# A change to a kernel

A Trainium2 kernel in raw Bass. Each change is traced through the code before it is run; then its result is given, and at the end why.

## The inputs

From the reference program:

~~~python
D_MODEL = 1024
BATCH = 1
SEQ = 256
DEPTH = 2
HEAD_DIM = 64
N_MIX_HEADS = D_MODEL // HEAD_DIM
CONV_WIDTH = D_MODEL // 4
CONV_GROUPS = CONV_WIDTH // HEAD_DIM
RET_HEADS = (N_MIX_HEADS - CONV_GROUPS) // 2
MOBA_HEADS = N_MIX_HEADS - CONV_GROUPS - RET_HEADS
RET_WIDTH = RET_HEADS * HEAD_DIM
MOBA_WIDTH = MOBA_HEADS * HEAD_DIM
IN_COLS = 4 * RET_WIDTH + 3 * MOBA_WIDTH + 3 * CONV_WIDTH
CONV_K = 3
RET_CHUNK = 128
MOBA_BLOCK = 256
MOBA_TOPK = 3
MOBA_Q_CHUNK = 16
REL_BUCKETS = 32
REL_MAX_DIST = 128
ROPE_BASE = 10000.0
D_FF = 256 * ((8 * D_MODEL // 3 + 255) // 256)
DN_ALPHA = (2.0 * DEPTH) ** 0.25
DN_BETA = (8.0 * DEPTH) ** -0.25
LN_EPS = 1e-5
F32 = jnp.float32
CTX_LEN = 256
GRID_W = 64
N_Q_HEADS = 8
N_KV_HEADS = 2
GQA_GROUP = N_Q_HEADS // N_KV_HEADS
Q_WIDTH = N_Q_HEADS * HEAD_DIM
KV_WIDTH = N_KV_HEADS * HEAD_DIM
CONV_WIDTH_2 = D_MODEL - Q_WIDTH
CONV_KERNEL = 31
IN_COLS_2 = Q_WIDTH + 2 * KV_WIDTH + 2 * CONV_WIDTH_2
Q_BLOCK = 128
def setup_inputs(seed=0):
    out = dict(first_inputs(seed))
    for name, value in second_inputs(seed + 1).items():
        if name != "x":
            out[name + "_2"] = value
    return out
def setup_inputs(seed=0):
    import zlib
    import numpy as np
    out = dict(_drawn_inputs(seed))
    spreads = {}
    factors = {'rel_bias': 3.522,
     'q_gain_2': 8.0,
     'k_gain_2': 8.0,
     'conv_b_2': 3.861,
     'ln_g_2': 4.602,
     'ln_b_2': 5.14,
     'beta_attn_2': 5.265,
     'beta_conv_2': 5.383,
     'final_g_2': 2.825}
    for name, (base, spread) in spreads.items():
        noise = np.random.default_rng([zlib.crc32(name.encode()), seed]).standard_normal(out[name].shape)
        drawn = base * np.exp(spread * noise) if base else spread * noise
        out[name] = __import__('jax').numpy.asarray(drawn.astype(out[name].dtype))
    for name, factor in factors.items():
        out[name] = (out[name] * factor).astype(out[name].dtype)
    return out
~~~

## The kernel

This version passes the check below. Parts that the changes do not touch are left out, as marked.

~~~python
from collections import namedtuple
from contextlib import ExitStack
import concourse.bass as bass
import numpy as np
from concourse import mybir
F32 = mybir.dt.float32
I32 = mybir.dt.int32
U32 = mybir.dt.uint32
ALU = mybir.AluOpType
ACT = mybir.ActivationFunctionType
AX = mybir.AxisListType.X
P = 128
D = 1024
S = 256
TT = S // P
DK = D // P
L = 2
HD = 64
RET_H, MOBA_H = 6, 6
RW, MW, CW1 = 384, 384, 256
QKV1 = 4 * RW + 3 * MW
FF = 2816
FT = FF // P
ALPHA = (2.0 * L) ** 0.25
LN_EPS = 1e-5
REL_BUCKETS, REL_MAX = 32, 128
MASKED = -1.0e30
QH, KVH = 8, 2
QW, KVW = QH * HD, KVH * HD
CW2, TAPS2 = 512, 31
HALO = TAPS2 // 2
QKV2 = QW + 2 * KVW
KV_WORDS = L * (KVH * S + S // P * KVW)
RMS_EPS = 1e-6
EH, EK, TOPK = 8, 128, 16
PICKS = EH * TOPK
WORDS = 6
N_EXP = EK * EK
LOW = -3.0e38
RING = 8
BESIDE = RING + TT
(SLOT_ROWS, SLOT_G, SLOT_PROJ, SLOT_KV, SLOT_W0B, SLOT_W1B, SLOT_W0A, SLOT_W1A,
 SLOT_W2A, SLOT_W2B, SLOT_W3A, SLOT_W3B) = range(12)
SLOT_FROM_TO = [(0, 72), (0, 76), (0, 76), (0, 76), (0, 256), (0, 256), (24, 256), (24, 256), (76, 256), (76, 256), (76, 256), (76, 256)]
SLOTS_OF_CHUNK = [(SLOT_W0A, SLOT_W0B), (SLOT_W1A,), (SLOT_W2A, SLOT_W2B), (SLOT_W3A, SLOT_W3B)]
PLACES = 8
Fetch = namedtuple("Fetch", ["slot", "place", "turn", "follows", "first"])
def ring_plan(n_rows):
    last, of_row, turns, in_place = [-1] * len(SLOT_FROM_TO), [], [0] * PLACES, [-1] * PLACES
    for n in range(n_rows):
        slot = min((i for i, (a, b) in enumerate(SLOT_FROM_TO) if a <= n < b), key=lambda i: (last[i], i))
        place = slot % PLACES
        of_row.append(Fetch(slot, place, turns[place], in_place[place], last[slot] < 0))
        last[slot] = in_place[place] = n
        turns[place] += 1
    return of_row, turns, last
ROW_AT, TURNS_TAKEN, LAST_USE = ring_plan(256)
NSCALE = 4
TAP_HEADS = 12
# ... lines 60 to 65 stand in the diff
WCOL = 4096
MODS_N, MODP, MODW = 6, 4, D // 4
MOD_SETUP, MOD_BESIDE = 2, 6
FRONT, SECOND, LOWER, UPPER, TAIL = range(5)
MOD_HOME = [FRONT, SECOND, SECOND, UPPER, LOWER, LOWER, TAIL, LOWER, UPPER, TAIL, LOWER, UPPER]
PAIRED_ROWS = [(0, 4, TOPK), (4, TOPK, 4)]
PAIRED = sum((a1 - a0) * nb for a0, a1, nb in PAIRED_ROWS)
C_ID, C_FLIP, C_IOTA = 0, P, 2 * P
C_COS1, C_SIN1 = C_IOTA + 16, C_IOTA + 16 + TT * 32
C_COS2, C_SIN2 = C_SIN1 + TT * 32, C_SIN1 + 2 * TT * 32
C_END = C_SIN2 + TT * 32
PER_LAYER = ("inputs_loaded rows_loaded late_rows_loaded stored groups_done dve_step silu_ready gates_loaded stat_ready "
             "root_ready norm_ready xT_ready cols_ready proj_ready conv_in_ready rot_ready qkT_ready max_ready probs_ready "
             "probsT_ready ret_ready conv_ready conv_read pad_ready diag_ready act_in_ready act_out_ready merged_ready "
             "catT_ready mix_read y_scale_ready y_read h_ready picksT_ready keysT_ready score_read up_read conv_done "
             "gelu_done hidden_ready picks_ready rows_used gelu_ready coef_ready weights_spread scaled_rows_used scale_ready "
             "h_copied sums_added down_read").split()
Signals = namedtuple("Signals", ["weights_loaded", *PER_LAYER])
class Groups:
    def __init__(self):
        self.n, self.at = 0, {}
    def mark(self, *name):
        self.n += 1
        self.at[name] = self.n
        return 1
    def of(self, *name):
        return self.at[name]
class Banks:
    def __init__(self, pe, banks):
        self.pe, self.banks, self.i, self.read_out = pe, banks, 0, {}
    def take(self, sem, value):
        b = self.banks[self.i % len(self.banks)]
        self.i += 1
        self.hold(b, sem, value)
        return b
    def in_turn(self):
        n = len(self.banks)
        return [self.banks[(self.i + j) % n] for j in range(n)]
    def leave_out(self, b):
        self.banks, self.i = [x for x in self.in_turn() if x != b], 0
    def put_back(self, b):
        self.banks, self.i = [b] + self.in_turn(), 0
    def hold(self, b, sem, value):
        if b in self.read_out:
            self.pe.wait_ge(*self.read_out[b])
        self.read_out[b] = (sem, value)
class Count:
    def __init__(self):
        self.n, self.reg, self.per = 0, 0, 0
    def next(self, step=1):
        self.n += step
        return self.value()
    def value(self):
        return self.n if self.per == 0 else self.n + self.reg * self.per
# ... lines 120 to 125 left out
def program(nc, A, out):
    with ExitStack() as ctx:
# ... lines 128 to 150 left out
        left_used = sem("left_used")
        beside_used = sem("beside_used")
# ... lines 153 to 160 left out
        layers = [layer_signals(l) for l in range(L)]
# ... lines 162 to 177 left out
        X = sbuf("X", [P, TT, D])
# ... lines 179 to 181 left out
        ROWS = sbuf("ROWS", [P, RING, D])
        H = sbuf("H", [P, TT, D])
# ... lines 184 to 192 left out
        XF = X[:].rearrange("p t d -> p (t d)")
        MODB = XF[0:1, 0:D]
        MODS = XF[:, D:D + 2 * MODW].rearrange("p (i n) -> p i n", i=2)
        COEF = sbuf("COEF", [P, TT, PICKS])
        BASE = sbuf("BASE", [P, 1])
        IDXV = [COEF[:, 1, :].bitcast(I32), sbuf("IDXV", [P, PICKS], I32)[:]]
# ... lines 199 to 219 left out
        def transposes(pe, s, banks, groups, name, src, n_k, sem_, base, width=P):
# ... lines 221 to 277 left out
        def beside_slot(l, n):
            i = (l * 2 * PICKS + n) % BESIDE
            return ROWS[:, i, :] if i < RING else ACC[:, i - RING, :]
# ... lines 281 to 283 left out
        def left_slot(i):
            return i if i < RING else 2 + (i - RING) % (RING - 2)
        def left_in(engine, i):
            slot = left_slot(i)
            beside = (L * 2 * PICKS - LEFT - 1 - slot) // BESIDE + 1
            engine.wait_ge(row_landed[slot], 16 * (beside + (1 if i < RING else 2 + (i - RING) // (RING - 2))))
        def left_fetch(i):
            m = PICKS - LEFT + i
            nc.gpsimd.indirect_dma_start(
                ROWS[:, left_slot(i), :], None, one_by_one, bass.IndirectOffsetOnAxis(IDXV[L - 1][:, m:m + 1], 0),
            ).then_inc(row_landed[left_slot(i)], 16)
# ... lines 295 to 357 left out
        def stream_buffers(ph, latent):
# ... lines 359 to 378 left out
            AR = ROWS[:].rearrange("p k d -> p (k d)")
# ... lines 380 to 427 left out
        def stream_pe_in(pe, s, banks, groups, B, beside=None, first=0, turned=0):
# ... lines 429 to 539 left out
        def peer_pe(pe, s, banks, groups, B, heads, first=0):
            def turn_h(t):
                pe.wait_ge(s.h_ready, t + 1)
                for j in range(2):
                    b = banks.take(s.xT_ready, 4 + t * 2 + j + 1)
                    for k in range(4):
                        o = (4 * j + k) * P
                        ins = nc.tensor.transpose(PS[:, b, k * P:(k + 1) * P], H[:, t, o:o + P], ident)
# ... lines 548 to 580 left out
        def latent_mixer_pe(pe, s, banks, groups, B, first):
# ... lines 582 to 677 left out
            for b in (2, 3):
                groups.at["left", b] = banks.read_out[b]
# ... lines 680 to 707 left out
        def stream_sp(sp, s, groups, B, l, who, beside=None, first=0, left=False, before=None):
# ... lines 709 to 722 left out
            else:
                before()
                gates()
                if left:
                    sp.wait_ge(left_used, LEFT)
                    sp.dma_start(cs_dram[L - 1], H[:, 0, :]).then_inc(s.stored, 16)
# ... lines 729 to 756 left out
        def stream_act_in(act, s, groups, B, nk, beside=None, left=False, turned=0, rooted=0):
# ... lines 758 to 764 left out
            for j in range(8):
# ... lines 766 to 768 left out
                if left and j == 0:
                    act.wait_ge(left_used, 2)
# ... lines 771 to 782 left out
        def context_mixer_act(act, s, groups, B, beside):
# ... lines 784 to 819 left out
            for t in range(TT):
                for c in range(2):
                    b = bank("y", c, t)
                    nc.scalar.activation(H[:, t, c * 512:(c + 1) * 512], PS[:, b, :], ACT.Copy, scale=ri[:, 0, t:t + 1]).then_inc(s.y_read, 1)
# ... lines 824 to 863 left out
        def latent_mixer_act(act, s, groups, B, left):
# ... lines 865 to 910 left out
            if left:
                act.wait_ge(s.stored, 16)
            for c in range(2):
                b = bank("product", "O", 0, c)
                nc.scalar.activation(H[:, 0, c * 512:(c + 1) * 512], PS[:, b, :], ACT.Copy, scale=ri[:, 0, 0:1]).then_inc(s.y_read, 1)
# ... lines 916 to 922 left out
            for b in (2, 3):
                act.wait_ge(*groups.at["left", b])
# ... lines 925 to 927 left out
            for c in range(2):
                b = bank("product", "Y", 1, c)
                nc.scalar.copy(H[:, 1, c * 512:(c + 1) * 512], PS[:, b, :]).then_inc(s.y_read, 1)
# ... lines 931 to 949 left out
        def copy_h(s, t):
            nc.scalar.copy(h_of(t), H[:, t, :]).then_inc(s.h_copied, 1)
        def softmax_act(act, s, B, t, h0, h1, searched):
            act.wait_ge(s.act_in_ready, searched)
            e = B["EI"][:, 2 + t, h0 * TOPK:h1 * TOPK]
            nc.scalar.activation(e, e, ACT.Exp).then_inc(s.act_out_ready, 1)
        def diag(k):
            side = (CT if k < 16 else XT)[:].rearrange("p k s -> p (k s)")
            return side[:, (k % 16) * P:(k % 16 + 1) * P]
        def stream_pool(pool, s, groups, B, left=False):
            if left:
                for i in range(LEFT):
                    if i >= RING:
                        pool.wait_ge(left_used, i - RING + 3)
                    else:
                        last = L * 2 * PICKS - LEFT - 1
                        pool.wait_ge(beside_used, last - (last - left_slot(i)) % BESIDE + 1)
                    left_fetch(i)
            pool.wait_ge(s.cols_ready, 1)
            for k in range(TAPS2):
                if k in (0, 16):
                    pool.wait_ge(s.groups_done, groups.of(*{0: ("xT", TT - 1, 1), 16: ("u", 7)}[k]))
                nc.gpsimd.tensor_scalar(diag(k), ident, B["COLC"][:, 3, k:k + 1], None, ALU.mult).then_inc(s.diag_ready, 1)
        def norm_steps(dve, s, link):
            cur = {"stat": 0}
            def statistic(ins):
                ins.then_inc(s.stat_ready, 1)
                cur["stat"] += 1
            def inverse(i, n):
                dve.wait_ge(s.root_ready, i + 1)
                link(nc.vector.reciprocal(ri[:, i % 2, 0:n], rt[:, i % 2, 0:n]))
                return ri[:, i % 2]
            def inverse_root(n, ins):
                statistic(ins)
                return inverse(cur["stat"] - 1, n)
            def sum_squares(src, width, n=TT):
                i = cur["stat"] % 2
                for t in range(n):
                    ins = nc.vector.tensor_tensor_reduce(PROD[:, 0:width], src(t), src(t), 1.0, 0.0, ALU.mult,
                                                         ALU.add, st[:, i, t:t + 1])
                    if t < n - 1:
                        link(ins)
                return ins
            return statistic, inverse, inverse_root, sum_squares
        def stream_dve_stat(dve, norms, SRC, t):
            statistic, _, _, sum_squares = norms
            statistic(sum_squares(lambda _: SRC[:, t, :], D, 1))
        def stream_dve_norm(dve, s, norms, B, SRC, t):
            r = norms[1](t, 1)
            nc.vector.tensor_scalar(CT_tok(B)[:, t, :], SRC[:, t, :], r[:, 0:1], None, ALU.mult).then_inc(s.norm_ready, 1)
        def stream_dve_cols(dve, s, groups, B):
            dve.wait_ge(s.groups_done, groups.of("cols"))
            b = groups.at["cols", "bank"]
            nc.vector.tensor_copy(B["MODC"][:, 0:8], PS[:, b, 136:144])
            nc.vector.tensor_scalar(B["MODC"][:, 8:16], PS[:, b, 144:152], 1.0, None, ALU.add)
            nc.vector.tensor_copy(B["COLC"][:].rearrange("p j n -> p (j n)"), PS[:, b, 0:136]).then_inc(s.cols_ready, 1)
        def stream_dve_head(dve, s, norms, groups, B, SRC, t):
            stream_dve_stat(dve, norms, SRC, t)
# ... lines 1008 to 1028 stand in the diff
            link(nc.vector.memset(B["PAD"][:, :, HALO + S:S + 2 * HALO], 0.0))
            dve.wait_ge(s.proj_ready, 4)
            q = B["PROJ"][:, :, 0:640].rearrange("p t (h d) -> p t h d", h=10)
            sq = B["QR"][:, :, 0:640].rearrange("p t (h d) -> p t h d", h=10)
            link(nc.vector.tensor_tensor(sq, q, q, ALU.mult))
            r = inverse_root(TT * 10, nc.vector.tensor_reduce(st[:, 0, :].rearrange("p (t h) -> p t h", t=TT), sq, AX, ALU.add))
            link(nc.vector.tensor_tensor(q, q, r[:, 0:TT * 10].rearrange("p (t h o) -> p t h o", t=TT, o=1).to_broadcast([P, TT, 10, HD]), ALU.mult))
            for i, (a, b) in enumerate(((0, 8), (8, 10))):
                gain = GAIN[:, i:i + 1, :].rearrange("p (t h) d -> p t h d", t=1)
                ins = nc.vector.tensor_tensor(q[:, :, a:b, :], q[:, :, a:b, :], gain.to_broadcast([P, TT, b - a, HD]), ALU.mult)
            link(ins)
            kdst = B["QR"][:, :, QW:].rearrange("p t (h c d) -> p t h c d", h=KVH, c=2)
            if latent:
                cos, sin = angles(C_COS2), angles(C_SIN2)
                for a, b in ((0, 8), (8, 10)):
                    src = B["PROJ"][:, :, a * HD:b * HD].rearrange("p t (h d) -> p t h d", h=b - a)
                    q1, q2 = src[:, :, :, 0:32], src[:, :, :, 32:64]
                    n = b - a
                    t1 = B["T1"][:, :, 0:n * 32].rearrange("p t (h d) -> p t h d", h=n)
                    t2 = B["T2"][:, :, 0:n * 32].rearrange("p t (h d) -> p t h d", h=n)
                    cb, sb_ = cos.to_broadcast([P, TT, n, 32]), sin.to_broadcast([P, TT, n, 32])
                    for half, (f1, f2, op) in enumerate(((cb, sb_, ALU.subtract), (sb_, cb, ALU.add))):
                        nc.vector.tensor_tensor(t1, q1, f1, ALU.mult)
                        link(nc.vector.tensor_tensor(t2, q2, f2, ALU.mult))
                        if a == 0:
                            dst = [B["QR"][:, :, 0:QW].rearrange("p t (h d) -> p t h d", h=n)[:, :, :, half * 32:half * 32 + 32]]
                        else:
                            dst = [kdst[:, :, :, c, half * 32:half * 32 + 32] for c in range(2)]
                        for d in dst:
                            ins = nc.vector.tensor_tensor(d, t1, t2, op)
                        link(ins)
            else:
                nc.vector.tensor_copy(B["QR"][:, :, 0:QW], B["PROJ"][:, :, 0:QW])
                for c in range(2):
                    ins = nc.vector.tensor_copy(kdst[:, :, :, c, :], B["PROJ"][:, :, QW:QW + KVW].rearrange("p t (h d) -> p t h d", h=KVH))
                link(ins)
            v0 = TT if latent else 0
            link(nc.vector.tensor_copy(B["V"][:, v0:v0 + TT, :], B["PROJ"][:, :, QW + KVW:QKV2]))
            if latent:
                for h in range(KVH):
                    nc.vector.tensor_copy(B["KT"][:, h, 0:S], B["KTC"][:].rearrange("p l h s -> p (l h) s")[:, bass.ds(l * KVH + h, 1), :].rearrange("p o s -> p (o s)"))
                link(nc.vector.tensor_copy(B["V"][:, 0:TT, :], B["VC"][:].rearrange("p l t n -> p l (t n)")[:, bass.ds(l, 1), :].rearrange("p o n -> p (o n)").rearrange("p (t n) -> p t n", t=TT)))
            dve.sem_inc(s.rot_ready, 1)
            nk = 2 * S if latent else S
            dve.wait_ge(s.conv_in_ready, 8)
            nc.vector.tensor_tensor(B["PAD"][:, :, HALO:HALO + S], B["U"][:, 0:4, :], B["U"][:, 4:8, :], ALU.mult).then_inc(s.pad_ready, 1)
            dve.wait_ge(s.pad_ready, 1)
        def taps_for(s, link, B):
            def tap_step(k):
                for j in range(3):
                    tap = B["COLC"][:, j, k:k + 1]
                    if k == 0:
                        ins = nc.vector.tensor_scalar(B["U"][:, j, :], B["PAD"][:, j, 0:S], tap, B["COLC"][:, j, TAPS2:TAPS2 + 1], ALU.mult, ALU.add)
                    else:
                        ins = nc.vector.scalar_tensor_tensor(B["U"][:, j, :], B["PAD"][:, j, k:k + S], tap, B["U"][:, j, :], ALU.mult, ALU.add)
# ... lines 1084 to 1088 left out
        def context_mixer_dve(dve, s, link, norms, groups, B, SRC):
            statistic, inverse, inverse_root, sum_squares = norms
# ... lines 1091 to 1134 left out
            for t in range(TT):
                dve.wait_ge(s.y_read, 2 * t + 2)
                for c in range(2):
                    dve.wait_ge(s.groups_done, groups.of("mix", c, t))
                    cols = slice(c * 512, (c + 1) * 512)
                    nc.vector.scalar_tensor_tensor(H[:, t, cols], PS[:, groups.at["mix", c, t, "bank"], :], o_scale[:, t:t + 1],
                                                   H[:, t, cols], ALU.mult, ALU.add).then_inc(s.mix_read, 1)
                dve.wait_ge(s.mix_read, 2 * t + 2)
                link(nc.vector.tensor_tensor(H[:, t, :], H[:, t, :], B["ROW"][0], ALU.mult))
                nc.vector.tensor_tensor(SRC[:, t, :], SRC[:, t, :], H[:, t, :], ALU.add).then_inc(s.merged_ready, 1)
                dve.wait_ge(s.merged_ready, 2 + t)
                r = inverse_root(1, sum_squares(lambda _: SRC[:, t, :], D, 1))
                link(nc.vector.scalar_tensor_tensor(H[:, t, :], SRC[:, t, :], r[:, 0:1], B["ROW"][2], ALU.mult, ALU.mult))
                nc.vector.tensor_tensor(H[:, t, :], H[:, t, :], B["ROW"][1], ALU.add).then_inc(s.h_ready, 1)
        def latent_mixer_dve(dve, s, link, norms, groups, B, SRC):
            statistic, inverse, _, _ = norms
# ... lines 1151 to 1176 left out
            def add_product(name, t, c, scale):
# ... lines 1178 to 1180 left out
                nc.vector.scalar_tensor_tensor(H[:, t, cols], PS[:, groups.at["product", name, t, c, "bank"], :], scale,
                                               H[:, t, cols], ALU.mult, ALU.add).then_inc(s.mix_read, 1)
            def onto_x(t):
                nc.vector.tensor_tensor(SRC[:, t, :], SRC[:, t, :], H[:, t, :], ALU.add).then_inc(s.merged_ready, 1)
                dve.wait_ge(s.merged_ready, 2 * t + 2)
            def scaled_h(t, i):
                r = inverse(i, 1)
                link(nc.vector.scalar_tensor_tensor(H[:, t, :], SRC[:, t, :], r[:, 0:1], B["ROW"][2], ALU.mult, ALU.mult))
            def shifted_h(t):
                nc.vector.tensor_tensor(H[:, t, :], H[:, t, :], B["ROW"][1], ALU.add).then_inc(s.h_ready, 1)
# ... lines 1191 to 1212 left out
            link(nc.vector.tensor_tensor(H[:, 0, :], H[:, 0, :], B["ROW"][0], ALU.mult))
            onto_x(0)
            statistic(squares(SRC[:, 0, :], 5, 0))
# ... lines 1216 to 1226 left out
            def second_gate():
                dve.wait_ge(s.mix_read, 4)
                link(nc.vector.scalar_tensor_tensor(H[:, 1, :], H[:, 1, :], ri[:, 0, 1:2], B["ROW"][0], ALU.mult, ALU.mult))
            def second_x():
                onto_x(1)
                statistic(squares(SRC[:, 1, :], 7, 0))
# ... lines 1233 to 1355 left out
        with ExitStack() as ph:
# ... lines 1357 to 1359 left out
            AR = ROWS[:].rearrange("p k d -> p (k d)")
            ACCF, HF = (x[:].rearrange("p t d -> p (t d)") for x in (ACC, H))
# ... lines 1362 to 1489 left out
            def context_sp(sp):
# ... lines 1491 to 1526 left out
                sp.dma_start(X[:], x_dram).then_inc(x_loaded, 16)
# ... lines 1528 to 1566 left out
            def context_dve(dve):
# ... lines 1568 to 1572 left out
                norms = norm_steps(dve, s, link)
                for t in range(TT):
                    stream_dve_stat(dve, norms, CX, t)
                    dve.wait_ge(s.stat_ready, t + 1)
                for t in range(TT):
                    stream_dve_norm(dve, s, norms, BC, CX, t)
                context_dve_cols(dve)
                dve.wait_ge(layers[0].stored, 16)
                stream_dve_in(dve, s, link, norms, groups, BC, CX, 0, False, 0, turned=TT)
                context_mixer_dve(dve, s, link, norms, groups, BC, CX)
# ... lines 1583 to 1593 left out
        with ExitStack() as ph:
# ... lines 1595 to 1640 left out
            def first_pe(pe):
                for l in range(L):
# ... lines 1643 to 1655 left out
                    for i, (c, t) in enumerate(PROJ_ORDER):
                        n = PROJ_CH[c][1]
                        if i in TURNS:
# ... lines 1659 to 1661 left out
                            for j in range(2):
                                b = banks.take(s.xT_ready, u * 2 + j + 1)
                                for k in range(4):
                                    o = (4 * j + k) * P
                                    ins = nc.tensor.transpose(PS[:, b, k * P:(k + 1) * P], X[:, u, o:o + P], ident)
# ... lines 1667 to 1752 left out
                    for t in range(TT):
                        pe.wait_ge(s.h_ready, t + 1)
                        for j in range(2):
                            b = banks.take(s.xT_ready, 4 + t * 2 + j + 1)
                            for k in range(4):
                                o = (4 * j + k) * P
                                ins = nc.tensor.transpose(PS[:, b, k * P:(k + 1) * P], X[:, t, o:o + P], ident)
                            ins.then_inc(s.groups_done, groups.mark("x1T", t, j))
                            groups.at["x1T", t, j, "bank"] = b
                        if t == 1:
                            pe.wait_ge(beside_used, 2 * PICKS * l + EARLY + TURNED + (RET_H + MOBA_H) * PER_HEAD + LATE)
                        for n in range(2):
                            nc.tensor.matmul(PS[:, 4 + 2 * t + n, :], ALPHAI[:], X[:, t, n * 512:(n + 1) * 512], start=True,
# ... lines 1766 to 1795 left out
            def first_sp(sp):
                for l in range(L):
# ... lines 1798 to 1856 left out
                    if l == 0:
                        sp.wait_ge(beside_used, 2 * PICKS)
                        sp.dma_start(cs_dram[l], PROD[:]).then_inc(s.stored, 16)
            def first_act(act):
# ... lines 1861 to 1868 left out
                def h_in_psum(l):
                    if l:
                        act.wait_ge(layers[l - 1].down_read, 2 * TT)
                    nc.scalar.copy(PS[:, 6:8, :].rearrange("p n d -> p (n d)"), H[:, l, :]).then_inc(layers[l].h_copied, 1)
                for l in range(L):
# ... lines 1874 to 1925 left out
                    for i in range(PAIRS):
                        if i == len(DOTS) - 1:
                            act.wait_ge(beside_used, 2 * PICKS * l + PICKS)
# ... lines 1929 to 1937 left out
            def first_dve(dve):
# ... lines 1939 to 1941 left out
                for l in range(L):
# ... lines 1943 to 1949 left out
                    def dots(n, h):
                        for m in range(taken["dots"], taken["dots"] + n):
                            beside_in(dve, l, m)
                            nc.vector.tensor_tensor_reduce(beside_slot(l, m), beside_slot(l, m), h, 1.0, 0.0, ALU.mult, ALU.add,
                                                           DOT[:, 0, m:m + 1]).then_inc(beside_used, 1)
                        taken["dots"] += n
                    def sums(n):
                        for m in range(taken["sums"], taken["sums"] + n):
                            slot, coef, total = beside_slot(l, PICKS + m), COEF[:, 0, m:m + 1], H[:, 0, :] if l else PROD[:]
                            beside_in(dve, l, PICKS + m)
                            if m == 0:
                                nc.vector.tensor_scalar(total, slot, coef, None, ALU.mult).then_inc(beside_used, 1)
                            else:
                                dve.wait_ge(beside_used, 2 * PICKS * l + PICKS + m)
                                nc.vector.scalar_tensor_tensor(total, slot, coef, total, ALU.mult, ALU.add).then_inc(beside_used, 1)
# ... lines 1965 to 2046 left out
                    def norm(t, halves, i, rows):
# ... lines 2048 to 2051 left out
                        dve.wait_ge(s.root_ready, i + 1)
                        link(nc.vector.reciprocal(ri[:, i % 2, 0:1], rt[:, i % 2, 0:1]))
                        for n in range(2):
                            ins = nc.vector.tensor_scalar(X[:, t, n * 512:(n + 1) * 512], halves(n), BN[:, t, 12:13],
                                                          ri[:, i % 2, 0:1], ALU.subtract, ALU.mult)
                        ins.then_inc(s.down_read, 1)
                        dve.wait_ge(s.down_read, i)
                        link(nc.vector.tensor_tensor(X[:, t, :], X[:, t, :], PROJ[:, 0, rows:rows + D], ALU.mult))
                        nc.vector.tensor_tensor(X[:, t, :], X[:, t, :], PROJ[:, 1, rows:rows + D], ALU.add).then_inc(s.h_ready, 1)
                    dve.wait_ge(s.late_rows_loaded, 32)
                    for t in range(TT):
                        for c in range(2):
                            dve.wait_ge(s.groups_done, groups.of("mix", c, t))
                            cols = slice(c * 512, (c + 1) * 512)
                            nc.vector.scalar_tensor_tensor(X[:, t, cols], X[:, t, cols], ALPHA, PS[:, groups.at["mix", c, t, "bank"], :],
                                                           ALU.mult, ALU.add).then_inc(s.mix_read, 1)
                        dve.wait_ge(s.mix_read, 2 * t + 2)
                        norm(t, lambda n: X[:, t, n * 512:(n + 1) * 512], 1 + t, 0)
                    dve.wait_ge(s.catT_ready, 4)
                    nc.vector.memset(APAD[:, :, :, 0:2], 0.0).then_inc(s.conv_done, 1)
                    def rows_beside(i):
                        if i < len(DOTS):
                            dots(DOTS[i], H[:, l, :])
                        else:
                            if i == len(DOTS):
                                dve.wait_ge(s.gelu_ready, 1)
                                link(nc.vector.tensor_tensor(COEF[:, 0, :], DOT[:, 0, :], WGT[:, l, :], ALU.mult))
                            sums(SUMS[l][i - len(DOTS)])
                    rows_beside(0)
                    def hidden(i, r):
                        dve.wait_ge(s.up_read, i + 1)
                        for k in range(3):
                            for j in range(2):
                                c = 2 * i + k * FT + j
                                tap = COLS[:, c:c + 1]
                                if k == 0:
                                    ins = nc.vector.tensor_scalar(HC[:, r, j, :], APAD[:, r, j, 0:S], tap, None, ALU.mult)
                                else:
                                    ins = nc.vector.scalar_tensor_tensor(HC[:, r, j, :], APAD[:, r, j, k:k + S], tap, HC[:, r, j, :], ALU.mult, ALU.add)
                            if k < 2:
                                link(ins)
                        ins.then_inc(s.conv_done, 1)
                        if i < PAIRS - 1:
                            rows_beside(1 + i)
                        dve.wait_ge(s.gelu_done, i + 1)
                        dve.wait_ge(s.groups_done, groups.of("up", i, 1))
                        if i >= 2:
                            dve.wait_ge(s.groups_done, groups.of("down", i - 2))
                        nc.vector.tensor_tensor(HG[r], HC[:, r], PS[:, 2 * r + 1, :].rearrange("p (j s) -> p j s", j=2), ALU.mult
                                                ).then_inc(s.hidden_ready, 1)
                    for i in range(PAIRS):
                        hidden(i, i % 2)
                    sums(BEHIND)
                    dve.wait_ge(s.rows_loaded, 32)
# ... lines 2106 to 2111 stand in the diff
                            dve.wait_ge(cleared, 2)
                            columns(l + 1)
                        if l + 1 == L:
                            latent_dve_head(dve, t)
            def first_pool(pool):
                for l in range(L):
                    fetches = 2 * PICKS - (LEFT if l else 0)
                    for n in range(fetches):
                        if l == 0 and n == 2:
                            pool.wait_ge(raw_loaded, 16 * 2)
                            pool.wait_ge(layers[1].groups_done, of_context.of("mod", L * MODS_N - 1))
                            clear_layer(pool, 0)
                        if l == 0 and n in (0, 2):
                            pool.wait_ge(layers[1].picks_ready, 1 + n // 2)
                        if l == 0 and n == RING:
                            pool.wait_ge(layers[1].groups_done, of_context.of("mod", 9))
                        if n == PICKS + 40:
                            pool.wait_ge(layers[l].groups_done, of_first[l].of("mix", 1, TT - 1))
                            if l:
                                pool.wait_ge(layers[0].stored, 16)
                            clear_layer(pool, 1 - l)
                        if l * 2 * PICKS + n >= BESIDE:
                            pool.wait_ge(beside_used, l * 2 * PICKS + n - BESIDE + 1)
                        index = IDX[:, l, :] if n < PICKS else IDXV[l]
                        nc.gpsimd.indirect_dma_start(
                            beside_slot(l, n), None, one_by_one, bass.IndirectOffsetOnAxis(index[:, n % PICKS:n % PICKS + 1], 0),
                        ).then_inc(row_landed[(l * 2 * PICKS + n) % BESIDE], 16)
        AR = ROWS[:].rearrange("p k d -> p (k d)")
        KX = AR[:, 0:2 * D].rearrange("p (t d) -> p t d", t=TT)
        KS = AR[:, 2 * D:4 * D].rearrange("p (t d) -> p t d", t=TT)
        KGATE = AR[:, 4 * D:5 * D]
        KVS = AR[:, 5 * D:5 * D + TT * 2 * KVW].rearrange("p (t n) -> p t n", t=TT)
        KD = AR[:, 6 * D:6 * D + TT * 2 * KVW].rearrange("p (t h c d) -> p t h c d", t=TT, h=KVH, c=2)
        KW = CT
        def keys_pe_cols(pe, s, banks, groups, B):
            pe.wait_ge(keys_loaded, 16 * 6)
            b = banks.take(s.cols_ready, 2)
            nc.tensor.transpose(PS[:, b, 0:16], MODR, ident[0:16, 0:16]).then_inc(s.groups_done, groups.mark("kcols"))
            groups.at["kcols", "bank"] = b
        def keys_pe_rows(pe, s, banks, groups):
            pe.wait_ge(s.norm_ready, 2 * TT)
            transposes(pe, s, banks, groups, "kxT", lambda t, k: KS[:, t, k * P:(k + 1) * P], DK, s.xT_ready, 8)
        def keys_pe_proj(pe, s, banks, groups):
            pe.wait_ge(s.xT_ready, 12)
            for t in range(TT):
                b = banks.take(s.proj_ready, 4 + t + 1)
                matmul_rows(pe, b, (0, 2 * KVW), lambda k: XT[:, k, t * P:(t + 1) * P], lambda k: KW[:, k, :], DK).then_inc(
                    s.groups_done, groups.mark("kproj", t))
                groups.at["kproj", t, "bank"] = b
        def keys_pe_turn(pe, s, banks, groups):
            pe.wait_ge(s.rot_ready, 2)
            transposes(pe, s, banks, groups, "kT", lambda t, k: KD[:, t, k].rearrange("p c d -> p (c d)"), KVH, s.qkT_ready, 3)
        def keys_sp(sp, s, B):
            sp.wait_ge(s.picks_ready, TT * EH)
# ... lines 2166 to 2228 left out
        with ExitStack() as ph:
# ... lines 2230 to 2232 left out
            of_layer = [Groups() for _ in range(L)]
            def latent_pe(pe):
                for l in range(L):
                    s, groups = layers[l], of_layer[l]
# ... lines 2237 to 2249 left out
                    for n in range(TT * PICKS):
# ... lines 2251 to 2266 left out
                        if l + 1 < L and n == NEXT_COLS:
# ... lines 2268 to 2270 left out
                            stream_pe_cols(pe, layers[l + 1], ahead, of_layer[l + 1], 2 + l)
                        if l + 1 < L and n == NEXT_TURN:
                            stream_pe_turn(pe, layers[l + 1], ahead, of_layer[l + 1], B, 0)
# ... lines 2274 to 2281 left out
            def latent_sp(sp):
                for l in range(L):
                    s, groups = layers[l], of_layer[l]
                    def before():
                        if l == 0:
                            sp.wait_ge(beside_used, L * 2 * PICKS - LEFT)
# ... lines 2288 to 2290 left out
                    stream_sp(sp, s, groups, B, l, 0, first=1, left=l == 0, before=before)
# ... lines 2292 to 2303 left out
                for t in range(TT):
                    sp.wait_ge(final_ready, t + 1)
                    sp.dma_start(out_dram[:, t, :], X[:, t, :]).then_inc(out_stored, 16)
                sp.wait_ge(out_stored, 16 * TT)
            def latent_act_head(act):
                act.wait_ge(cleared, 3)
                stream_act_head(act, layers[0], of_layer[0], B, 0)
            def latent_act(act):
                for l in range(L):
                    s, groups = layers[l], of_layer[l]
                    stream_act_in(act, s, groups, B, 2 * S, left=l == 0, turned=1)
                    later = latent_mixer_act(act, s, groups, B, l == 0)
                    def softmax(k):
                        t, h0, h1 = FOUND[k]
                        softmax_act(act, s, B, t, h0, h1, TT + t * EH + h1)
                    softmax(0)
                    for n in range(TT * PICKS):
                        t, m = divmod(n, PICKS)
                        if n in later:
                            later[n]()
                        if l == 0 and n == KEYS_ROOT7:
                            root(act, s, TT, 8, 1.0 / D, 1)
                        if l == 0 and n == KEYS_ROWS:
                            keys_act_rows(act, s, groups, B)
                        if l == 0 and n == KEYS_PROJ:
                            keys_act_proj(act, s, groups)
                        if l == 0 and n == KEYS_ROOT8:
                            root(act, s, TT * KVH, 9, 1.0 / HD, 1)
                        if l == 0 and n == KEYS_TURN:
                            keys_act_turn(act, s, groups, B)
                        if l + 1 == L and n == FINAL_ROOT:
                            root(act, s, 1, 8, 1.0 / D, 1)
                        if l + 1 < L and n == NEXT_ROOT:
                            act.wait_ge(cleared, 4)
                            root(act, layers[l + 1], 1, 0, 1.0 / D, 1)
                        if l + 1 < L and n == NEXT_COLUMNS:
                            stream_act_turn(act, layers[l + 1], of_layer[l + 1], B, 0)
                        if n in SOFTMAX_AT:
                            softmax(SOFTMAX_AT[n])
                        one = slice(m, m + 1)
                        act.wait_ge(s.rows_used, n + 1)
                        nc.scalar.activation(DOT[:, t, one], DOT[:, t, one], ACT.Gelu).then_inc(s.gelu_ready, 1)
                        act.wait_ge(s.weights_spread, group_of(n) + 1)
                        act.wait_ge(s.gelu_ready, n + 1)
                        nc.scalar.activation(COEF[:, t, one], DOT[:, t, one], ACT.Copy, scale=WGT[:, t, one]).then_inc(s.coef_ready, 1)
                        if n >= NSCALE:
                            act.wait_ge(s.scaled_rows_used, n - NSCALE + 1)
                        act.wait_ge(s.coef_ready, n + 1)
                        nc.scalar.activation(SCALE[:, n % NSCALE, :], ident, ACT.Copy, scale=COEF[:, t, one]).then_inc(s.scale_ready, 1)
                root(act, layers[L - 1], 1, 9, 1.0 / D, 1)
            links, norms = [], []
            def latent_dve_head(dve, t):
                if t == 0:
                    dve.wait_ge(cleared, 3)
# ... lines 2358 to 2364 stand in the diff
                    if t == 0:
                        dve.wait_ge(final_loaded, 16)
                    nc.vector.scalar_tensor_tensor(X[:, t, :], X[:, t, :], r[:, 0:1], FG[:], ALU.mult, ALU.mult).then_inc(final_ready, 1)
                for l in range(L):
                    s, groups, link = layers[l], of_layer[l], links[l]
                    statistic, inverse = norms[l][0:2]
                    stream_dve_in(dve, s, link, norms[l], groups, B, X, l, True, 1 + l, left=l == 0, turned=TT - l)
                    within, later = latent_mixer_dve(dve, s, link, norms[l], groups, B, X)
                    search_keys, search_pairs, softmax_tail = search_for(dve, s, link, B, HEADS2, True, TT)
                    def search(head, step):
                        t, h = divmod(head, EH)
                        (search_keys, search_pairs)[step](t, h, h + 1)
                    def onto_stream(t):
                        dve.wait_ge(s.rows_loaded, 16)
                        sums = PS[:, SUMS2[t]:SUMS2[t] + 2, :].rearrange("p n d -> p (n d)")
                        dve.wait_ge(s.scaled_rows_used, (t + 1) * PICKS)
                        link(nc.vector.tensor_tensor(ACC[:, t, :], sums, B["ROW"][2], ALU.mult))
                        nc.vector.tensor_tensor(X[:, t, :], X[:, t, :], ACC[:, t, :], ALU.add).then_inc(s.sums_added, 1)
                        dve.wait_ge(s.sums_added, t + 1)
                    search(0, 0)
                    within["key"]()
                    search(0, 1)
                    for n in range(TT * PICKS):
                        t, m = divmod(n, PICKS)
                        if m == 0:
                            dve.wait_ge(s.h_copied, t + 1)
                        pair_in(dve, l, n)
                        nc.vector.tensor_tensor_reduce(u_of(n), u_of(n), h_of(t), 1.0, 0.0, ALU.mult, ALU.add, DOT[:, t, m:m + 1]
                                                       ).then_inc(s.rows_used, 1)
                        if n in later:
                            later[n]()
                        if n in SPREAD_AT:
                            softmax_tail(*FOUND[SPREAD_AT[n]], SPREAD_AT[n])
                        if n in SEARCH_AT:
                            search(*SEARCH_AT[n])
                        if n == PICKS + 6:
                            onto_stream(0)
                        if l == 0 and n in KEYS_STEP:
                            keys_dve(dve, s, link, groups, B, statistic, inverse, KEYS_STEP[n])
                        if l + 1 == L and n == FINAL_STAT:
                            stream_dve_stat(dve, norms[l], X, 0)
                        if l + 1 == L and n == FINAL_NORM:
                            final(0)
                        if l + 1 < L and n == NEXT_STAT:
                            dve.wait_ge(cleared, 4)
                            stream_dve_stat(dve, norms[l + 1], X, 0)
                        if l + 1 < L and n == NEXT_NORM:
                            stream_dve_norm(dve, layers[l + 1], norms[l + 1], B, X, 0)
                        if l + 1 < L and n == NEXT_READ:
                            stream_dve_cols(dve, layers[l + 1], of_layer[l + 1], B)
                    onto_stream(1)
                    if l + 1 < L:
                        nc.vector.tensor_scalar(BASE[:], BASE[:], float(N_EXP), None, ALU.add)
                stream_dve_stat(dve, norms[L - 1], X, 1)
                final(1)
            def latent_pool(pool):
                for l in range(L):
                    s, groups = layers[l], of_layer[l]
                    stream_pool(pool, s, groups, B, left=l == 0)
# ... lines 2424 to 2540 left out
~~~

## The check

Each version is built for the chip and then run in the instruction-level simulator with its race detector on. The run must end, and the outputs must be finite and agree with the reference within bounds. A version can fail by a data race, a semaphore race, a deadlock, NaN or inf, wrong values, a read of memory that it has not written, or a refusal by the build. The simulator fills memory that was never written with NaN and refuses most reads of bytes that still belong to an earlier tile. The race detector takes semaphore waits and drains, with what follows from them, as order. Queue order serves between TensorE's matmuls and transposes, except in the row-tile case below; on another engine it does not order a compute instruction's write after an earlier compute instruction's read, whatever the distance. It also counts as data races, when nothing orders them, two engines on one PSUM bank and 32-partition quadrant, reads included; two matmuls from different row tiles of one tiling mode into one bank and quadrant; and two Pool instructions in which different Q7 cores both read or both write the same 16 partitions, the cores being counted from each operand's start partition. A wait on an engine's compute instruction covers its earlier compute instructions. Most reads of SBUF or PSUM bytes last written under another tensor's name are refused, padding included.

## Change 1, to the kernel above

~~~diff
--- before.py
+++ after.py
@@ -60,6 +60,7 @@
 def taps_at(i):
     return range(TAPS2 * i // TAP_HEADS, TAPS2 * (i + 1) // TAP_HEADS)
 LEFT = 26
+LEFT_FIRST, LEFT_SECOND = 5, 8
 FOUND = [(0, 0, 1), (0, 1, 2)] + [(t, 2 * q, 2 * q + 2) for t in range(TT) for q in range(4) if t + q]
 UPS = 3
 WS = 4
@@ -1008,21 +1009,20 @@
             if t == 0:
                 stream_dve_cols(dve, s, groups, B)
             stream_dve_norm(dve, s, norms, B, SRC, t)
+        def left_sums(dve, i0, i1):
+            for i in range(i0, i1):
+                m = PICKS - LEFT + i
+                left_in(dve, i)
+                dve.wait_ge(*((left_used, i) if i else (beside_used, L * 2 * PICKS - LEFT)))
+                nc.vector.scalar_tensor_tensor(H[:, 0, :], ROWS[:, left_slot(i), :], COEF[:, 0, m:m + 1], H[:, 0, :], ALU.mult, ALU.add
+                                               ).then_inc(left_used, 1)
         def stream_dve_in(dve, s, link, norms, groups, B, SRC, l, latent, stage, left=False, turned=0):
             statistic, inverse, inverse_root, sum_squares = norms
-            def left_sums():
-                for i in range(LEFT):
-                    m = PICKS - LEFT + i
-                    left_in(dve, i)
-                    if i:
-                        dve.wait_ge(left_used, i)
-                    nc.vector.scalar_tensor_tensor(H[:, 0, :], ROWS[:, left_slot(i), :], COEF[:, 0, m:m + 1], H[:, 0, :], ALU.mult, ALU.add
-                                                   ).then_inc(left_used, 1)
             for t in range(TT):
                 if t >= turned:
                     stream_dve_head(dve, s, norms, groups, B, SRC, t)
             if left:
-                left_sums()
+                left_sums(dve, LEFT_SECOND, LEFT)
             dve.wait_ge(gains_loaded, 16 * 4 * (stage + 1))
             link(nc.vector.tensor_scalar(GAIN[:, 0, :], GAIN[:, 0, :], HD ** -0.5, None, ALU.mult))
             nc.vector.memset(B["PAD"][:, :, 0:HALO], 0.0)
@@ -2106,6 +2106,8 @@
                     for t in range(TT):
                         if t:
                             sums(PICKS - (LEFT if l else 0) - taken["sums"])
+                            if l:
+                                left_sums(dve, 0, LEFT_FIRST)
                         dve.wait_ge(s.groups_done, groups.of(*(("down_first",), ("down", PAIRS - 1))[t]))
                         norm(t, lambda n: PS[:, 4 + 2 * t + n, :], 3 + t, D)
                         if t == 0 and l + 1 < L:
@@ -2358,7 +2360,12 @@
                     links.extend(dve_chain(dve, s) for s in layers)
                     norms.extend(norm_steps(dve, s, link) for s, link in zip(layers, links))
                 dve.wait_ge(layers[1].h_ready, TT + t + 1)
-                stream_dve_head(dve, layers[0], norms[0], of_layer[0], B, X, t)
+                stream_dve_stat(dve, norms[0], X, t)
+                if t == 0:
+                    stream_dve_cols(dve, layers[0], of_layer[0], B)
+                else:
+                    left_sums(dve, LEFT_FIRST, LEFT_SECOND)
+                stream_dve_norm(dve, layers[0], norms[0], B, X, t)
             def latent_dve(dve):
                 def final(t):
                     r = norms[L - 1][1](8 + t, 1)
~~~

### Trace

1. Hunks in order.
   - Hunk 1 adds `LEFT_FIRST, LEFT_SECOND = 5, 8`, two Python constants.
   - Hunk 2 lifts `left_sums` to program level with a range `i0, i1`. Its wait at i = 0 becomes `beside_used` at `L * 2 * PICKS - LEFT`. `stream_dve_in` now runs 8 to 26. Touched: ROWS slots, COEF[:, 0], H[:, 0, :], `row_landed`, `left_used`.
   - Hunk 3 runs rows 0 to 5 in `first_dve`, layer 1, t = 1, after the last `sums` and before the wait for the last "down" group.
   - Hunk 4 opens `stream_dve_head` in `latent_dve_head` and puts rows 5 to 8 between statistic and norm of t = 1.

2. Ranges. 0..4, 5..7 and 8..25 are 26 rows, each once and in Vector program order. `latent_dve` passes `left=l == 0` and `turned=TT - l`, so `stream_dve_in` runs no head at l = 0 and goes straight to row 8. The context call has `left` False. In hunk 3 `if l:` admits only layer 1, and `if t:` only t = 1. The names used (`left_in`, `left_slot`, ROWS, COEF, H) all belong to the enclosing program scope. The order of DVE work is what moved; the set of rows did not.

3. Is the running total ready at row 0? In layer 1 `sums` targets `H[:, 0, :]`. PICKS = 8 * 16 = 128. The call just before is `sums(PICKS - (LEFT if l else 0) - taken["sums"])`, so it stops at m = 102. `beside_used` then stands at 256 + 128 + 102 = 486. The new wait asks for 512 - 26 = 486: the last `sums` instruction itself. The Trainium skill's Vector page warns that a same-engine read after write is unsafe without a semaphore, and this wait supplies one. Row 5 waits for `left_used` 5 and row 8 for 8, so both seams between ranges are ordered likewise.

4. Coefficients. Row i takes m = 102 + i, so 102 to 127. `rows_beside` writes the whole of `COEF[:, 0, :]` through `link` before the sums of that layer. The latent ScalarE step that rewrites COEF from DOT comes after `s.rows_used`, which DVE increments only in `latent_dve`. COEF[:, 1, :] aliases IDXV[0], while the left fetches index with `IDXV[L - 1]`, a separate tensor. Nothing overlaps.

5. Do rows 0 to 7 reach their slots without needing a later DVE instruction? `stream_pool` issues i < 8 after `last - (last - left_slot(i)) % BESIDE + 1` with last = 485. Slot 0 gives 481, slot 5 gives 486, slot 6 gives 477, slot 7 gives 478. All are at most 486, reached before `left_sums(dve, 0, LEFT_FIRST)`. So the first eight fetches need nothing from `left_used`. The DVE count wanted for slot 0 is 485 // 10 + 1 = 49 earlier landings, so 16 * 50; slot 7 has 478 // 10 + 1 = 48, so 16 * 49. One further fetch per slot meets it.

6. Can Pool be held before those fetches? `first_pool` ends with fetch n = 229 of layer 1, which waits for `beside_used` 256 + 229 - 10 + 1 = 476. Its `clear_layer` at n = 168 waits for a layer 1 "mix" group and `layers[0].stored`, both earlier than these sums. `latent_pool` starts with `stream_pool`, whose left loop comes first, before `cols_ready`. The composition of the phases per engine is in omitted lines. However, `latent_dve_head`, already called inside `first_dve`, waits for latent "cols" and root signals, so the printed code treats the phases as chained engine streams with `cleared` between them. No printed wait closes a cycle.

7. Reuse of slots. Fetch 8 goes to slot 2 and waits for `left_used` 3, that is rows 0, 1 and 2. Fetch 13 goes to slot 7 and waits for 8, given by `latent_dve_head`. Fetch 14 goes to slot 2 and waits for 9, row 8 done. Fetch 25 goes to slot 2 + 17 % 6 = 7 and waits for 20, row 19 done (slot 2 + 11 % 6 = 7). DVE row 8 waits on slot 2 for 16 * (49 + 2). Row 7, in the head, needs no refill at all. The split at 8 = RING therefore blocks on no refetch.

8. Early release of slots 0 and 1. ScalarE has `act.wait_ge(left_used, 2)` at `j == 0`. Formerly this also implied that both latent heads had finished; now the count 2 is reached before the second. Does that write rely on the lost order? The loop has eight steps, and B["U"] is read as 8 blocks of S, 2048 floats, just two ROWS slots. Each block spans 256 tokens; the lines that issue its matmuls are left out, but Pool's `("u", 7)` and `("xT", TT - 1, 1)` marks place these groups after the turn of both token tiles. The second turn needs `norm_ready` from t = 1, which now comes after row 7. The bytes themselves are last read by rows 0 and 1, and refills use slots 2 to 7 only. The wait for 2 still covers the old data.

9. H[:, 0, :] at its new, earlier time. `h_in_psum(l)` reads H[:, l, :], so layer 1 reads H[:, 1, :]; `dots` does the same. H[:, 0, :] was already being written by `sums` in layer 1. SP reads it only after `left_used` reaches LEFT, and ScalarE overwrites it only after `s.stored` 16. No second user enters the earlier interval.

10. Neighbours inside `latent_dve_head`. The replacement keeps stat, cols for t = 0, then norm. For t = 1, `stream_dve_stat` writes PROD and `st`, and the three left rows touch neither. `norms[0]` was filled at t = 0, and `inverse(1, 1)` still waits for `root_ready` 2. The left rows increment only `left_used`, so `stat_ready` and `dve_step` counts stay as they were. The delayed wait for the "down" group in `first_dve` also delays `norm(1)`, but the "down" group itself needs nothing that DVE gives after row 0. PSUM banks are held a little longer, without a new access.

11. Legality. The moved instruction is the same `scalar_tensor_tensor` with ROWS, a [P, 1] COEF scalar and H, all SBUF operands spanning all partitions. They start at partition 0, so the quadrant hazard on the Vector page does not arise. No tensor grows and no space sum changes.

12. Weighing. The riskiest new access is row 0 read and accumulated inside `first_dve`. `left_in` closes the landing, and `beside_used` 486 closes the accumulator. The residual risk is the unseen Pool composition of step 6 and the omitted ScalarE lines of step 8; neither shows a fault. The forecast is that the version passes.

Verdict before the run: it passes the check (chance of passing: 85 in 100).

### Result

The version passed the check. It also gave the right result on a Trainium2 chip.

## Why change 1 passed

A near version deadlocked:

~~~text
DeadlockException: Deadlock detected!
simulate(): machine quiescent with 19 timeline(s) still parked — deadlock:
  core 0 I-14975: parked on SemWait { wait: SyncWait { sync_type: semaphore, id: 141, ant_name: Some("left_used"), wait_mode: sem_ge_imm, wait_value: Some(8), wait_reg: None }, receive_overhead_ns: 7 }
  core 0 I-20495: parked on SemWait { wait: SyncWait { sync_type: semaphore, id: 141, ant_name: Some("left_used"), wait_mode: sem_ge_imm, wait_value: Some(6), wait_reg: None }, receive_overhead_ns: 8 }
[cut]
~~~

From that version to this one:

~~~diff
--- before.py
+++ after.py
@@ -1021,10 +1021,5 @@
             for t in range(TT):
                 if t >= turned:
-                    stream_dve_stat(dve, norms, SRC, t)
-                    if t == 0:
-                        stream_dve_cols(dve, s, groups, B)
-                    if left and t == TT - 1:
-                        left_sums(dve, LEFT_FIRST, LEFT_SECOND)
-                    stream_dve_norm(dve, s, norms, B, SRC, t)
+                    stream_dve_head(dve, s, norms, groups, B, SRC, t)
             if left:
                 left_sums(dve, LEFT_SECOND, LEFT)
@@ -2366,5 +2361,10 @@
                     norms.extend(norm_steps(dve, s, link) for s, link in zip(layers, links))
                 dve.wait_ge(layers[1].h_ready, TT + t + 1)
-                stream_dve_head(dve, layers[0], norms[0], of_layer[0], B, X, t)
+                stream_dve_stat(dve, norms[0], X, t)
+                if t == 0:
+                    stream_dve_cols(dve, layers[0], of_layer[0], B)
+                else:
+                    left_sums(dve, LEFT_FIRST, LEFT_SECOND)
+                stream_dve_norm(dve, layers[0], norms[0], B, X, t)
             def latent_dve(dve):
                 def final(t):
~~~

The easiest place to break was the middle range, rows 5 to 7, at the seam between the two phases. `stream_dve_in` is called for the latent stream with `turned=TT - l`, so at l = 0 `turned` is 2 and the body under `if t >= turned:` never runs; both heads run early, in `latent_dve_head`.

The near version put `left_sums(dve, LEFT_FIRST, LEFT_SECOND)` under that test while `latent_dve_head` still called plain `stream_dve_head`. Rows 0 to 4 left `left_used` at 5, rows 5 to 7 were never emitted, and row 8 waited at `dve.wait_ge(*((left_used, i) ...` for 8. That fits the parked wait for 8. The parked wait for 6 fits Pool's `left_used, i - RING + 3` at i = 11, since i = 10 needs only the 5 reached. The message names no engine, so both owners are likely, not stated.

Here the `else:` branch in `latent_dve_head`, reached at t = 1, emits rows 5 to 7. The code's rule is that the three ranges must together emit 26 increments, each wait's increments ahead of it. Rows 0 to 7 need only `beside_used` up to 486 for their fetches, which the last `sums` before them supplies.

The trace in hindsight. The forecast was right. Steps 2, 5 and 7 decided it: 26 rows once each, with the first eight fetches independent of `left_used`.

In step 5, slot 0 gives 485 - 5 + 1 = 481 and slot 5 gives 486 in `beside_used`, and 485 // 10 + 1 = 49 holds. Step 8's order of the matmul groups rests partly on left-out lines, as does step 6's Pool composition. The result settles both doubts in the simulator; the chip run gave the right result.

To carry over. When a semaphore-counted loop is split into ranges placed at several call sites, check with the actual call arguments (here `turned`) that every range is emitted, and that the fetch for each row needs only increments issued before that row.
